# A change to a kernel

A Trainium2 kernel in Tile. Each change is traced through the code before it is run; then its result is given, and at the end why.

## The inputs

From the reference program:

~~~python
D_MODEL = 1024
BATCH = 1
SEQ = 512
DEPTH = 2
GRID_W = 64
CTX_LEN = 256
D_MIX = D_MODEL
CONV_W = D_MIX // 4
CONV_GROUPS = 4
CONV_K = 31
GLA_W = D_MIX // 4
GLA_HEADS = 4
GLA_DV = GLA_W // GLA_HEADS
GLA_DK = GLA_DV // 2
GLA_RANK = 16
GLA_GATE_NORM = 16.0
GLA_CHUNK = 64
ATT_W = D_MIX - CONV_W - GLA_W
HEAD_DIM = 64
N_HEADS = ATT_W // HEAD_DIM
N_KV_HEADS = 2
Q_BLOCK = 128
ROPE_BASE = 10000.0
ROT_FREQS = HEAD_DIM // 4
D_FF = 2816
N_MOD = 9
EPS = 1e-6
IN_SIZES = (CONV_W, CONV_W, GLA_HEADS * GLA_DK, GLA_HEADS * GLA_DK, GLA_W, GLA_W,
            GLA_RANK, GLA_RANK, ATT_W, N_KV_HEADS * HEAD_DIM, N_KV_HEADS * HEAD_DIM)
IN_WIDTH = sum(IN_SIZES)
kernel_name = "hymba_style_conv_gla_gqa_macaron_dit"
_drawn_inputs = setup_inputs
def setup_inputs(seed: int = 0) -> dict:
    key = jax.random.key(seed)
    ks = jax.random.split(key, 20)
    nrm = lambda k, shape, s: jax.random.normal(k, shape, jnp.float32) * s
    D = D_MODEL
    return {
        "x": nrm(ks[0], (BATCH, SEQ, D), 1.0),
        "c": nrm(ks[1], (BATCH, D), 1.0),
        "ctx": nrm(ks[2], (BATCH, CTX_LEN, D), 1.0),
        "c_ctx": nrm(ks[3], (D,), 1.0),
        "w_ada": nrm(ks[4], (DEPTH, D, N_MOD * D), 0.5 * D ** -0.5),
        "b_ada": nrm(ks[5], (DEPTH, N_MOD * D), 0.02),
        "g_norm": 1.0 + nrm(ks[6], (DEPTH, 3, D), 0.02),
        "w_ffn_in": nrm(ks[7], (DEPTH, 2, D, 2 * D_FF), D ** -0.5),
        "w_ffn_out": nrm(ks[8], (DEPTH, 2, D_FF, D), D_FF ** -0.5),
        "w_in": nrm(ks[9], (DEPTH, D, IN_WIDTH), D ** -0.5),
        "w_out": nrm(ks[10], (DEPTH, D_MIX, D), D_MIX ** -0.5),
        "w_dw": nrm(ks[11], (DEPTH, CONV_K, CONV_W), CONV_K ** -0.5),
        "b_dw": nrm(ks[12], (DEPTH, CONV_W), 0.02),
        "conv_norm_g": 1.0 + nrm(ks[13], (DEPTH, CONV_W), 0.02),
        "conv_norm_b": nrm(ks[14], (DEPTH, CONV_W), 0.02),
        "w_gla_gate": nrm(ks[15], (DEPTH, 2, GLA_RANK, GLA_HEADS * GLA_DK), GLA_RANK ** -0.5),
        "b_gla_gate": nrm(ks[16], (DEPTH, 2, GLA_HEADS * GLA_DK), 0.1),
        "gla_norm_g": 1.0 + nrm(ks[17], (DEPTH, GLA_HEADS, GLA_DV), 0.02),
        "q_norm_g": 1.0 + nrm(ks[18], (DEPTH, HEAD_DIM), 0.02),
        "k_norm_g": 1.0 + nrm(ks[19], (DEPTH, HEAD_DIM), 0.02),
    }
def setup_inputs(seed=0):
    import zlib
    import numpy as np
    out = dict(_drawn_inputs(seed))
    spreads = {}
    factors = {'ctx': 2.811,
     'g_norm': 6.318,
     'b_dw': 43.465,
     'conv_norm_g': 64.0,
     'conv_norm_b': 64.0,
     'b_gla_gate': 8.0,
     'gla_norm_g': 8.0,
     'q_norm_g': 8.0,
     'k_norm_g': 8.0}
    for name, (base, spread) in spreads.items():
        noise = np.random.default_rng([zlib.crc32(name.encode()), seed]).standard_normal(out[name].shape)
        drawn = base * np.exp(spread * noise) if base else spread * noise
        out[name] = __import__('jax').numpy.asarray(drawn.astype(out[name].dtype))
    for name, factor in factors.items():
        out[name] = (out[name] * factor).astype(out[name].dtype)
    return out
~~~

## The kernel

This version passes the check below. Parts that the changes do not touch are left out, as marked.

~~~python
import collections
import itertools
from contextlib import ExitStack
import concourse.bass as bass
import concourse.tile as tile
from concourse import mybir
from concourse._compat import with_exitstack
F32 = mybir.dt.float32
F32R = mybir.dt.float32r
I32 = mybir.dt.int32
AF = mybir.ActivationFunctionType
ALU = mybir.AluOpType
AX = mybir.AxisListType
PSUM = bass.MemoryType.PSUM
P = 128
D = 1024
KT = D // P
NX = 512
NCT = 256
T = NX + NCT
DEPTH = 2
FT = 22
# ... lines 23 to 29 left out
O_BDW = O_WDW + 62
O_CNG = O_BDW + 2
O_CNB = O_CNG + 2
# ... lines 33 to 39 stand in the diff
G_HM = 256
G_SEL = 260
G_UM = 262
# ... lines 43 to 52 left out
SEGX = (0, NX)
SEGC = (NX, NCT)
SLOTS = {"a": 4, "b": 4, "c": 2, "d": 6, "A": 8, "E": 5, "F": 4, "v": 1, "q": 2, "m": 4}
# ... lines 56 to 59 left out
PC = [0, 1, 0, 1, 1, 1, 1, 0]
TAPS = 16
TP = 0
# ... lines 63 to 71 left out
HEADS = 4
RAW = 4
RING = 5
DRAW = 2
DRING = 3
@with_exitstack
def backbone_kernel(ctx: ExitStack, tc: tile.TileContext, xT_d, cT_d, wada_d, w1_d, w2_d, wt_d, wk_d, wo_d,
                    cst_d, glb_d, out_d):
    nc = tc.nc
    const = ctx.enter_context(tc.tile_pool(name="const", bufs=1))
    wp = ctx.enter_context(tc.tile_pool(name="wp", bufs=1))
    sp = ctx.enter_context(tc.tile_pool(name="sp", bufs=1))
    sm = ctx.enter_context(tc.tile_pool(name="sm", bufs=4))
    big = ctx.enter_context(tc.tile_pool(name="big", bufs=2, space=PSUM))
# ... lines 86 to 92 stand in the diff
    sc = spad[:, :2 * KT].rearrange("p (k v) -> p k v", v=2)
    ident = glb[:, G_ID:G_ID + P]
    ones = glb[:, G_ONE:G_ONE + 1]
# ... lines 96 to 100 left out
    def slot(tag, name, shape=(P, T), dt=F32):
        return sp.tile(list(shape), dt, tag=tag, name=name, bufs=SLOTS[tag[0]])
    def htiles(g, name, n=T):
# ... lines 104 to 108 left out
    def smlt(name, shape=(P, 512), tag="sml"):
        return sml.tile(list(shape), F32, tag=tag, name=name, bufs=2 if tag == "sml" else 1)
    def load(src, n=1024):
        r = wp.tile([P, 1024], F32, tag="raw", name="raw", bufs=RAW)
        nc.sync.dma_start(out=r[:, :n], in_=src)
# ... lines 114 to 120 stand in the diff
        w = wp.tile([P, 2, 512], F32R, tag=tag, name=tag, bufs=RING if tag == "w" else DRING)
        split(w[:, 0, :n], w[:, 1, :n], src)
        return w[:, 0], w[:, 1]
    def load_split(src, n=512):
        r = load(src, 2 * n)
        u = [unit(r[:, i * n:(i + 1) * n], ("w", "wd")[i]) for i in range(2)]
        return lambda k: tuple(v[:, k % 4 * P:(k % 4 + 1) * P] for v in u[k // 4])
    def split(hi, lo, src):
        nc.scalar.copy(out=hi, in_=src)
        nc.vector.tensor_tensor(out=lo, in0=src, in1=hi.bitcast(F32), op=ALU.subtract)
    def rsqrt(v, n):
# ... lines 132 to 136 left out
        nc.vector.tensor_scalar(out=nv, in0=v, scalar1=-0.5, scalar2=None, op0=ALU.mult)
# ... lines 138 to 156 left out
    def ada(l, todo):
# ... lines 158 to 163 left out
        nxt = fetch(*work[0])
        yield
        for i, (m, half, b) in enumerate(work):
            nv = 1 if l == DEPTH - 1 and m >= 5 else 2
            if b == 0:
                ps = smlt("adaps", tag="ao")
            for k, r in enumerate(nxt):
                nc.tensor.matmul(out=ps[32 * k:32 * k + 32, :], lhsT=spad[:, 2 * (4 * b + k):][:, :32], rhs=r, start=b == 0,
                                 stop=b == 1, skip_group_check=True, tile_position=(0, 32 * k))
            if i + 1 < len(work) and b == 0:
                nxt = fetch(*work[i + 1])
            if b == 1:
                a = slot("q", "adasb", (P, 512))
                nc.scalar.copy(out=a, in_=ps)
                if i + 1 < len(work):
                    nxt = fetch(*work[i + 1])
                yield
                ps = smlt("adapt", tag="ao")
                for s in range(4):
                    nc.tensor.matmul(out=ps[:, 2 * s:2 * s + 2], lhsT=a[:, s * P:(s + 1) * P], rhs=sev,
                                     start=True, stop=True, skip_group_check=True)
                ada_out(l, m, range(4 * half, 4 * half + 4), nv, lambda v: ps[:, v:8:2])
            yield
# ... lines 187 to 193 stand in the diff
        nc.vector.memset(spad[:, 2 * KT:], 0.0)
        tags = itertools.cycle(["a2"] * 4 + ["b2"] * 4 + ["d2"] * 6 + ["a1"] * 4 + ["b1"] * 4 + ["d1"] * 6)
        for m in (1, 0):
            ps = smlt("adaps", tag=("ao", "pj")[m])
            for k in range(KT):
                for half in range(2):
                    r = slot(next(tags), "adaw", (P, 512))
                    nc.sync.dma_start(out=r, in_=wada_d[l, m, k, :, half * 512:(half + 1) * 512])
                    for s in range(4):
                        c = 2 * (4 * half + s)
# ... lines 204 to 206 left out
            yield
    def chain(*gens):
        for g in gens:
            yield from g
    def advance(gen, n=1):
        for _ in range(n):
            if next(gen, StopIteration) is StopIteration:
# ... lines 214 to 221 stand in the diff
            t0, n = seg
            self.n[t0] += 1
            if self.n[t0] == 1:
                nc.scalar.activation(out=self.acc[:, t0:t0 + n], in_=xt[k][:, t0:t0 + n], func=AF.Square)
                return False
            s = slot("m", "sq", (P, 512))
            nc.scalar.activation(out=s[:, :n], in_=xt[k][:, t0:t0 + n], func=AF.Square)
            if self.n[t0] < KT:
                nc.vector.tensor_tensor(out=self.acc[:, t0:t0 + n], in0=self.acc[:, t0:t0 + n], in1=s[:, :n],
                                        op=ALU.add)
                return False
            self.last[t0] = s
            return True
        def spread(self, seg):
            t0, n = seg
            nt = n // P
            srcs = [self.acc[:, t0:t0 + n], self.last[t0][:, :n]]
            st = bigt("st")
            self.rb = rb = st[:, 512:1024]
            for i, src in enumerate(srcs):
                for t in range(nt):
                    nc.tensor.matmul(out=st[:, t:t + 1], lhsT=src[:, t * P:(t + 1) * P], rhs=ones,
                                     start=(i == 0 and t == 0), stop=(i == len(srcs) - 1 and t == nt - 1), skip_group_check=True)
            var = sm.tile([P, 4], F32, tag="var", name="var")
            nc.vector.tensor_scalar(out=var[:, :nt], in0=st[:, :nt], scalar1=1.0 / D, scalar2=EPS,
                                    op0=ALU.mult, op1=ALU.add)
            r = rsqrt(var[:, :nt], nt)
            yield
            for t in range(nt):
                nc.tensor.transpose(out=rb[:, t * P:(t + 1) * P], in_=r[:, t:t + 1].to_broadcast([P, P]),
                                    identity=ident)
# ... lines 253 to 259 stand in the diff
        def feed(self, seg, k, j):
            done = self.square(seg, k)
            if seg == SEGX:
                advance(self.pending, PD[j])
            if done:
                advance(self.pending, KT)
                self.pending = self.finish(seg)
                if seg == SEGX:
                    advance(self.pending, KT + 2)
        def finish(self, seg):
            l, j = self.l, self.j
            t0, n = seg
            v = 0 if t0 < NX else 1
            if self.hh is None:
                self.hh, self.hl = htiles(self.g, "n")
            yield from self.spread(seg)
            rb = self.rb
            for k in range(KT):
                a = slot("F", "nrm")
                hi, lo = self.hh[k][:, t0:t0 + n], self.hl[k][:, t0:t0 + n]
                shift = mods[l][:, v, 3 * j * KT + k:3 * j * KT + k + 1]
                nc.vector.scalar_tensor_tensor(out=a[:, :n], in0=xt[k][:, t0:t0 + n],
                                               scalar=gs[l][:, v, j * KT + k:j * KT + k + 1], in1=rb[:, :n],
                                               op0=ALU.mult, op1=ALU.mult)
                nc.scalar.activation(out=hi, in_=a[:, :n], func=AF.Identity, bias=shift)
                nc.vector.scalar_tensor_tensor(out=lo, in0=a[:, :n], scalar=shift, in1=hi.bitcast(F32), op0=ALU.add,
                                               op1=ALU.subtract)
                yield
    class Combos(Stats):
# ... lines 289 to 299 stand in the diff
            a, b = h * self.nh, (h + 1) * self.nh
# ... lines 301 to 360 stand in the diff
        for o, (t0, n) in zip(outs, segs):
            nc.tensor.matmul(out=o, lhsT=w[0], rhs=m[1][:, t0:t0 + n], start=False, stop=False)
        for o, (t0, n) in zip(outs, segs):
            nc.tensor.matmul(out=o, lhsT=w[1], rhs=m[0][:, t0:t0 + n], start=False, stop=last)
    def add_gated(l, mod, d, seg, o):
        t0, n = seg
        for a, b, v in ((t0, min(t0 + n, NX), 0), (max(t0, NX), t0 + n, 1)):
            if b > a:
                x = xt[d][:, a:b]
                nc.vector.scalar_tensor_tensor(out=x, in0=o[:, a - t0:b - t0],
                                               scalar=mods[l][:, v, mod * KT + d:mod * KT + d + 1],
                                               in1=x, op0=ALU.mult, op1=ALU.add)
    def plan():
        last = FT // 2 - 1
# ... lines 375 to 386 stand in the diff
                    for _ in range(at.get(r, 0)):
                        seq.append(("d", c - 1, d))
                        d += 1
                seq.append(("g", f))
        return seq
    PLAN = plan()
    class Feed:
        def __init__(self, l, i):
            self.units = collections.deque()
            self.free = 0
            self.src = self.ups(l, i)
            self.dunits = collections.deque()
            self.dsrc = self.downs(l, i)
        def fill(self, n):
            for _ in range(n):
                u = next(self.src, None)
                if u is None:
                    self.free += 1
                else:
                    self.units.append(u)
        def dfill(self, n):
            for _ in range(n):
                u = next(self.dsrc, None)
                if u is not None:
                    self.dunits.append(u)
# ... lines 412 to 414 left out
            return [self.dunits.popleft() for _ in range(n)]
        def downs(self, l, i):
            lo, hi = slice(0, 512), slice(512, 1024)
# ... lines 418 to 428 stand in the diff
            raws, s1 = {}, {}
            loads = [("h", f) for f in range(HEADS)] + [("u", f) for f in range(FT)]
            made = itertools.count()
            def stage(n):
                while len(raws) <= n and len(raws) < len(loads):
                    kind, f = loads[len(raws)]
                    raws[kind, f] = [load(w1_d[l, i, f])] + ([load(w1_d[l, i, FT + f])] if kind == "u" else [])
            def sums(f):
                if f >= FT or f in s1:
                    return
                ra, ru = raws["u", f]
                s1[f] = slot("q", "s1", (P, 512))
                pool(s1[f], ru[:, lo], ru[:, hi], ALU.add)
                pool(ru[:, lo], ra[:, lo], ru[:, lo])
                if f < HEADS:
                    pool(ra[:, lo], s1[f], ra[:, lo])
                    pool(ra[:, hi], ra[:, hi], ra[:, lo])
            def one(f, r):
                ra, ru = raws["u", f]
# ... lines 448 to 458 stand in the diff
                if item[0] == "h1":
                    yield unit(raws["h", item[1]][0][:, lo])
                elif item[0] == "h2":
                    yield unit(raws["h", item[1]][0][:, hi])
                    if item[1] == 1:
                        stage(HEADS)
                    elif item[1] == 3:
                        stage(HEADS + 1)
                        sums(0)
# ... lines 468 to 474 stand in the diff
                    if r == 4 and f % 2 == 1 and f + 2 == FT - 1:
                        stage(HEADS + f + 1)
                        sums(f + 1)
                    elif r == 4 and f > 1 and f + 1 < FT:
                        sums(f + 1)
            rs = []
            for n, (f, c) in enumerate([(FT - 1, lo)] + [(f, hi) for f in range(FT - 4, FT)]):
                rs.append(load(w2_d[l, i, f, :, c], 512))
                if n:
                    yield unit(rs.pop(0)[:, :512])
            yield unit(rs.pop(0)[:, :512])
# ... lines 486 to 493 stand in the diff
            feed.fill(held[0])
            held[0] = n
        def prod(o, b, start):
            (hi, lo), = feed.get(1)
            for p in range(4):
                ws = slice(p * P, (p + 1) * P)
                for e, (w, m) in enumerate(((hi, b[p][0]), (hi, b[p][1]), (lo, b[p][0]))):
                    nc.tensor.matmul(out=o, lhsT=w[:, ws], rhs=m, start=start and p == 0 and e == 0,
                                     stop=p == 3 and e == 2, skip_group_check=True)
# ... lines 503 to 509 stand in the diff
        def tick():
            ticks[0] += 1
            n, first = ticks[0], 2 * HEADS + 8
# ... lines 513 to 516 left out
            advance(fill[0], n - ticks[1])
            ticks[1] = n
# ... lines 519 to 554 stand in the diff
            ds = slice(d % 4 * P, (d % 4 + 1) * P)
            for q in range(len(w)):
                mm3([o[:, :seg[1]]], (w[q][0][:, ds], w[q][1][:, ds]), g[q], [seg], q == 0, q == len(w) - 1)
            add_gated(l, 3 * j + 2, d, seg, o)
        flip = itertools.cycle(["sml", "pj", "sml"])
        w = [None]
        def down(g, d):
            if d % 4 == 0:
                w[0] = feed.dget(2)
            for seg in segs:
                down_seg(w[0], g, d, seg, next(flip))
            if d % 4 == 3:
                feed.dfill(2)
        def tail(g):
# ... lines 569 to 577 stand in the diff
            feed.dfill(DRING)
# ... lines 579 to 586 stand in the diff
                advance(cb.pending)
                tick()
# ... lines 589 to 600 stand in the diff
                                     skip_group_check=True)
            mark(main)
            g, ups = {}, {}
            turn = 0
            for item in PLAN[2 * HEADS:]:
                kind, f, *r = item
# ... lines 607 to 617 stand in the diff
                        ups[f] = Up(f, head.pop(f)[0] if f in head else None, banks)
                    ups[f].product(r[0])
                    if f < FT - 2:
                        tick()
                elif kind == "g":
                    g[f] = ups.pop(f).pair()
# ... lines 624 to 627 left out
    PJ = ("pj", "ao")
    SWAP = [(i + 16) % 32 for i in range(32)]
    def col(l, o):
        return cst[l][:, o:o + 1]
    def mix(l, nm, last, gr, new_norm, ends, feed):
# ... lines 633 to 649 left out
        def pair(a, b, *more):
            todo = (a, b) + more
            gens = [proj(m, [SEGC, SEGX] if segs == both else segs, ev, 1) for m, segs, ev in todo]
            for g, (_, segs, _) in zip(gens, todo):
                if segs == both:
                    advance(g, KT)
            for _ in range(KT):
                advance(gens[0])
                advance(gens[1])
            for g in gens[2:]:
                advance(g, KT)
# ... lines 661 to 672 left out
        def inv_rms(st, nt):
            var = sm.tile([P, 12], F32, tag="var12", name="var12")
            nc.vector.tensor_scalar(out=var[:, :2 * nt], in0=st[:, :nt, :].rearrange("p t h -> p (t h)"),
                                    scalar1=1.0 / 64, scalar2=EPS, op0=ALU.mult, op1=ALU.add)
            return rsqrt(var[:, :2 * nt], 2 * nt)
        def spread(r, nt):
            rb = bigt("spread")
            w = slot("F", "rexp", (P, 12, 64))
            nc.scalar.copy(out=w[:, :2 * nt, :], in_=r.unsqueeze(2).to_broadcast([P, 2 * nt, 64]))
            wv = w.rearrange("p a b -> p (a b)")
            for t in range(nt):
                nc.tensor.transpose(out=rb[:, t * P:(t + 1) * P], in_=wv[:, t * P:(t + 1) * P], identity=ident)
            return rb
        pk = park.tile([P, KT, T], F32, name=f"park{l}", tag=f"park{l}")
        for k in range(KT):
            nc.sync.dma_start(out=pk[:, k, :no], in_=xt[k][:, :no])
        csn = wp.tile([P, 1024], F32, tag="raw", name="csn", bufs=RAW)
# ... lines 690 to 695 stand in the diff
        for c in range(2):
            nc.gpsimd.memset(hx[c][:, 0:15], 0.0)
            nc.gpsimd.memset(hx[c][:, NX + 15:NX + 30], 0.0)
            if not last:
# ... lines 700 to 702 left out
        def conv_in(c):
            sg = slot(gG, "sg")
            cv.append(slot("E", "cacc"))
            def ev_gate(p, s, sg=sg):
                nc.scalar.activation(out=sg[:, s], in_=p, func=AF.Sigmoid)
            def ev_val(p, s, sg=sg, c=c):
                dst = hx[c][:, 15:15 + NX] if s.start == 0 else hc[:, c, 15:15 + NCT]
                nc.vector.tensor_tensor(out=dst, in0=sg[:, s], in1=p, op=ALU.mult)
# ... lines 711 to 740 left out
        for t in range(6):
            p = tp[t]
            nc.scalar.copy(out=vt[t // 3][:, t % 3, :], in_=p[:, 0:256])
            nc.scalar.copy(out=av[:, t, :], in_=p[:, 256:384])
            gk = sm.tile([P, 32], F32, tag="gk", name="gk")
            nc.scalar.copy(out=gk, in_=p[:, 384:416])
            gp = smlt("gp", (32, P))
# ... lines 748 to 751 left out
        pair(*conv_in(0))
        la = [slot(gB, f"la{i}", (P, 3, 256)) for i in range(2)]
        zs = []
        for i in range(2):
# ... lines 756 to 762 stand in the diff
            zs.append((z, u))
        for i, (z, u) in enumerate(zs):
            lv = la[i].rearrange("p t c -> p (t c)")
            nc.scalar.activation(out=u, in_=u, func=AF.Ln, bias=1.0)
            nc.vector.scalar_tensor_tensor(out=lv, in0=z[:, :T], scalar=0.0, in1=u, op0=ALU.min, op1=ALU.subtract)
# ... lines 768 to 770 left out
        for i in range(2):
# ... lines 772 to 776 left out
            ee = slot("F", "ee", (P, 3, 2, P))
            nc.scalar.activation(out=ee.rearrange("p t d c -> p (t d c)"), in_=ep[:, :T], func=AF.Exp)
            kp = smlt("kp", (P, 3, P))
# ... lines 780 to 800 left out
        order = [list(range(8, 12)) + list(range(0, 8)), list(range(11, 7, -1)) + list(range(7, -1, -1))]
# ... lines 802 to 859 left out
        def gla_norm():
# ... lines 861 to 866 left out
            for a in range(2):
# ... lines 868 to 870 left out
                for t0, n in own:
                    rb = pjt("orb")
# ... lines 873 to 879 left out
        def gate(a):
            def ev_r(p, s):
                sr = slot("F", "sr", (P, 512))
                n = s.stop - s.start
                nc.scalar.activation(out=sr[:, :n], in_=p, func=AF.Silu)
                nc.vector.tensor_tensor(out=oT[a][:, s], in0=oT[a][:, s], in1=sr[:, :n], op=ALU.mult)
            run(proj(6 + a, own, ev_r))
# ... lines 887 to 894 left out
        def keys_():
# ... lines 896 to 899 left out
            for t0, n in both:
                rb = pjt("krb")
# ... lines 902 to 959 left out
        def taps():
            for c in range(2):
                for j in range(CONV_K):
                    w = col(l, O_WDW + c * CONV_K + j)
                    for t0, n in own:
                        a = cv[c][:, t0:t0 + n]
                        src = hx[c][:, j:j + n] if t0 == 0 else hc[:, c, j:j + n]
# ... lines 967 to 973 left out
        def group_norm(c):
            acc = cv[c]
# ... lines 976 to 987 left out
            for t0, n in own:
                rb = pjt("crb")
# ... lines 990 to 993 left out
            nc.scalar.activation(out=acc[:, :no], in_=acc[:, :no], func=AF.Silu, scale=col(l, O_CNG + c),
                                 bias=col(l, O_CNB + c))
# ... lines 996 to 1049 left out
        def normalize(m):
            sm_, ao = sums[m], aos[m]
# ... lines 1052 to 1055 left out
            for t0, n in own:
                yield
                rb = smlt("arb", tag="ao") if TP else pjt("arb")
# ... lines 1059 to 1064 left out
        nh = len(heads)
# ... lines 1066 to 1090 left out
        with tc.manual_schedule(engines={mybir.EngineType.PE}):
            for i in range(nh + 7):
# ... lines 1093 to 1103 left out
                if LA <= i < nh + LA:
                    flip_probs(*heads[i - LA])
                if i % 2 == 0 and 4 <= i < nh + 4:
# ... lines 1107 to 1110 left out
        for k in range(KT):
            xt[k] = slot("A", f"xt{k}")
            nc.sync.dma_start(out=xt[k][:, :no], in_=pk[:, k, :no])
        nx = new_norm()
        def out_seg(w, d, h):
            t0, n = seg = ends[h]
            o = smlt("op", tag=("pj", "ao")[d % 2] if h else "sml")
# ... lines 1118 to 1138 stand in the diff
    first = ada_first(0)
    advance(first)
    cb = Combos(0, 0, T // 2)
    for k in range(KT):
        xt[k] = slot("A", f"xt{k}")
        nc.sync.dma_start(out=xt[k], in_=xT_d[:, k, :])
    advance(first, 2)
    both = [SEGX, SEGC]
    halves = [(0, T // 2), (T // 2, T // 2)]
    for l in range(DEPTH):
        ends_of[l, 0] = [SEGC, SEGX]
        ends_of[l, 1] = [SEGX] if l == DEPTH - 1 else halves
    feeds = {(l, i): Feed(l, i) for l in range(DEPTH) for i in range(2)}
    feeds[0, 0].fill(RING)
# ... lines 1153 to 1162 stand in the diff
        nxt = Norm(l, 1, "1")
        todo = range(2, N_MOD) if l == 0 else range(5, N_MOD)
        ffn(l, 0, cb, both, (ada(l, todo), len(todo)), nxt.feed, feeds[l, 0], None)
        cb = mix(l, nxt, last, "1", lambda: Combos(l, 2, NX // 2 if last else T // 2),
                 [(0, NX // 2), (NX // 2, NX // 2)] if last else halves, feeds[l, 1])
        if not last:
            lazy = []
            def after(seg, d, j):
                if not lazy:
                    lazy.append(Combos(l + 1, 0, T // 2))
                lazy[0].feed(int(seg[0] > 0), d, j)
            ffn(l, 1, cb, both, (ada(1, range(5)), 5), after, feeds[l, 1], feeds[l + 1, 0])
            cb = lazy[0]
        else:
            def store(seg, d, j):
                t0, n = seg
                nc.sync.dma_start(out=out_d[:, d, t0:t0 + n], in_=xt[d][:, t0:t0 + n])
            ffn(l, 1, cb, [SEGX], none, store, feeds[l, 1], None)
def _layout(inputs):
# ... lines 1182 to 1185 left out
    xT = np.concatenate([g["x"][0].T, g["ctx"][0].T], axis=1)
    r["xT"] = f(xT.reshape(KT, P, T).transpose(1, 0, 2))
    r["cT"] = f(np.stack([g["c"][0], g["c_ctx"]], axis=1).reshape(KT, P, 2).transpose(1, 0, 2))
    r["wada"] = f(g["w_ada"].reshape(DEPTH, KT, P, N_MOD, D).transpose(0, 3, 1, 2, 4))
    r["w1"] = f(g["w_ffn_in"].reshape(DEPTH, 2, KT, P, 2 * FT, P).transpose(0, 1, 4, 3, 2, 5)
                .reshape(DEPTH, 2, 2 * FT, P, D))
    r["w2"] = f(g["w_ffn_out"].reshape(DEPTH, 2, FT, P, D))
# ... lines 1193 to 1206 left out
    cst = np.zeros((DEPTH, P, CSTW), np.float32)
    for l in range(DEPTH):
# ... lines 1209 to 1215 left out
        c[:, O_KN] = np.tile(g["k_norm_g"][l], 2)
# ... lines 1217 to 1222 left out
def _consts():
# ... lines 1224 to 1227 left out
    half = (i[:, None] // 64) == (i[None, :] // 64)
# ... lines 1229 to 1242 left out
    lo = (i % 64)[:, None], np.arange(64)[None, :]
# ... lines 1244 to 1248 left out
def kernel(**inputs):
# ... lines 1250 to 1254 left out
    for name, a in _layout(inputs).items():
        arrays[f"in_{name}_dram"] = a
        args.append(nc.dram_tensor(f"in_{name}_dram", a.shape, mybir.dt.from_np(a.dtype), kind="ExternalInput").ap())
    args.append(nc.dram_tensor("out_0_dram", (P, KT, NX), F32, kind="ExternalOutput").ap())
# ... lines 1259 to 1263 left out
~~~

## The check

Each version is built for the chip and then run in the instruction-level simulator with its race detector on. The run must end, and the outputs must be finite and agree with the reference within bounds. A version can fail by a data race, a semaphore race, a deadlock, NaN or inf, wrong values, a read of memory that it has not written, or a refusal by the build. The simulator fills memory that was never written with NaN and refuses most reads of bytes that still belong to an earlier tile. Tile gives a tile its slot at its first write; tiles of one tag take their slots in the order in which the code first writes them, while other ready work may be reordered; a deadlock over slots is found when the kernel is built.

## Change 1, to the kernel above

~~~diff
--- before.py
+++ after.py
@@ -33,7 +33,8 @@
 O_GLG = O_CNB + 2
 O_QN = O_GLG + 2
 O_KN = O_QN + 1
-O_WG = O_KN + 1
+CSTS = O_KN + 1
+O_WG = CSTS
 CSTW = O_WG + 256
 G_ID = 0
 G_CEN = 128
@@ -86,7 +87,7 @@
     sml = ctx.enter_context(tc.tile_pool(name="sml", bufs=2, space=PSUM))
     park = ctx.enter_context(tc.tile_pool(name="park", bufs=1, space=bass.MemoryType.DRAM))
     glb = const.tile([P, GLBS], F32, name="glb")
-    cst = [const.tile([P, CSTW], F32, name=f"cst{l}") for l in range(DEPTH)]
+    cst = [const.tile([P, CSTS], F32, name=f"cst{l}") for l in range(DEPTH)]
     mods = [const.tile([P, 2, N_MOD * KT], F32, name=f"mods{l}") for l in range(DEPTH)]
     gs = [const.tile([P, 2, 3 * KT], F32, name=f"gs{l}") for l in range(DEPTH)]
     spad = const.tile([P, 2 * KT + 30], F32, name="spad")
@@ -114,7 +115,7 @@
         return r
     def load_half(src):
         r = wp.tile([P, 512], F32, tag="rawd", name="rawd", bufs=DRAW)
-        nc.sync.dma_start(out=r, in_=src)
+        nc.sync.dma_start(out=r[:, :src.shape[1]], in_=src)
         return r
     def unit(src, tag="w"):
         n = src.shape[1]
@@ -187,7 +188,7 @@
     def ada_first(l):
         cT = slot("c2", "cT", (P, KT, 2))
         nc.sync.dma_start(out=cT, in_=cT_d)
-        nc.sync.dma_start(out=cst[l], in_=cst_d[l])
+        nc.sync.dma_start(out=cst[l], in_=cst_d[l][:, :CSTS])
         nc.sync.dma_start(out=glb[:, :P], in_=glb_d[:, :P])
         nc.sync.dma_start(out=glb[:, G_ONE:], in_=glb_d[:, G_ONE:GLBS])
         nc.scalar.activation(out=sc, in_=cT, func=AF.Silu)
@@ -214,8 +215,8 @@
                 return
     xt = [None] * KT
     class Stats:
-        def __init__(self):
-            self.acc = slot("v", "acc")
+        def __init__(self, tag):
+            self.acc = slot(tag, "acc")
             self.last = {}
             self.n = collections.Counter()
         def square(self, seg, k):
@@ -253,7 +254,7 @@
             yield
     class Norm(Stats):
         def __init__(self, l, j, g):
-            super().__init__()
+            super().__init__("v")
             self.l, self.j, self.g = l, j, g
             self.hh = None
             self.pending = iter(())
@@ -289,11 +290,14 @@
         TAGS = {"b": ["a2"] * 4 + ["b2"] * 4, "13": ["d2"] * 4 + ["c1"] * 2 + ["d1"] * 2, "24": ["a1"] * 4 + ["b1"] * 4,
                 "22": ["d1"] * 4}
         def __init__(self, l, j, nh):
-            super().__init__()
-            self.l, self.j, self.nh = l, j, nh
+            super().__init__("E")
+            self.l, self.j, self.nh, self.w = l, j, nh, nh + 2
+            self.r = slot("v", "rinv", (P, 2, self.w))
+            nc.gpsimd.memset(self.r[:, :, nh:], 1.0)
             self.pending = iter(())
-            self.x = {n: [] for n in ("11", "21", "22", "T1", "T2", "T3", "T4")}
-            self.h0 = []
+            self.x = {n: [None] * 4 for n in ("11", "21", "22", "T1", "T2", "T3", "T4")}
+            self.b = {}
+            self.have = collections.Counter()
         def half(self, h):
             return (h * self.nh, self.nh)
         def parts(self, h):
@@ -301,60 +305,49 @@
             return [(t, n, v) for t, n, v in ((a, min(b, NX) - a, 0), (max(a, NX), b - max(a, NX), 1)) if n > 0]
         def feed(self, h, k, j):
             done = self.square(self.half(h), k)
-            if h:
-                advance(self.pending, PC[j])
+            advance(self.pending)
+            l, nh = self.l, self.nh
+            i, p = divmod(k, 4)
+            if (h, p) not in self.b:
+                self.b[h, p] = slot("FE"[h], f"h{h}", (P, 2, self.w))
+            a = self.b[h, p]
+            for t, n, v in self.parts(h):
+                o = t - h * nh
+                nc.scalar.activation(out=a[:, i, o:o + n], in_=xt[k][:, t:t + n], func=AF.Copy,
+                                     scale=gs[l][:, v, self.j * KT + k:self.j * KT + k + 1])
+            c = 3 * self.j * KT + k
+            nc.scalar.copy(out=a[:, i, nh:], in_=mods[l][:, v, c:c + 1].to_broadcast([P, 2]))
+            self.have[h, p] += 1
+            if self.have[h, p] == 2:
+                self.combine(h, p)
             if done:
-                if h:
-                    advance(self.pending, KT)
-                self.pending = self.build(h)
-        def pair(self, name, src, tags, names):
-            i = len(self.x[names[0]])
-            hi = slot(tags[2 * i], name + "h", (P, 2, self.nh), F32R)
-            lo = slot(tags[2 * i + 1], name + "l", (P, 2, self.nh), F32R)
+                self.pending = chain(self.pending, self.factors(h))
+        def factors(self, h):
+            yield from self.spread(self.half(h))
+            nc.scalar.copy(out=self.r[:, h, :self.nh], in_=self.rb[:, :self.nh])
+            yield
+        def pair(self, name, src, tags, p, names):
+            hi = slot(tags[2 * p], name + "h", (P, 2, self.w), F32R)
+            lo = slot(tags[2 * p + 1], name + "l", (P, 2, self.w), F32R)
             split(hi, lo, src)
             for e, n in enumerate(names):
-                self.x[n].append((hi[:, e], lo[:, e]))
-        def normed(self, p, h, rb):
-            l, j = self.l, self.j
-            a = slot("FE"[h], f"h{h}", (P, 2, self.nh))
-            for i in range(2):
-                k = p + 4 * i
-                for t, n, v in self.parts(h):
-                    o = t - h * self.nh
-                    nc.vector.scalar_tensor_tensor(out=a[:, i, o:o + n], in0=xt[k][:, t:t + n],
-                                                   scalar=gs[l][:, v, j * KT + k:j * KT + k + 1], in1=rb[:, o:o + n],
-                                                   op0=ALU.mult, op1=ALU.mult)
-                    nc.scalar.activation(out=a[:, i, o:o + n], in_=a[:, i, o:o + n], func=AF.Identity,
-                                         bias=mods[l][:, v, 3 * j * KT + k:3 * j * KT + k + 1])
-            return a
-        def build(self, h):
-            nh = self.nh
-            yield from self.spread(self.half(h))
-            rb = self.rb
+                self.x[n][p] = hi[:, e], lo[:, e]
+        def combine(self, h, p):
+            a = self.b[h, p]
             if h == 0:
-                for p in range(4):
-                    a = self.normed(p, h, rb)
-                    self.h0.append(a)
-                    self.pair("xb", a, self.TAGS["b"], ("11", "21"))
-                    yield
+                self.pair("xb", a, self.TAGS["b"], p, ("11", "21"))
                 return
-            h1 = []
-            for p, b in enumerate(self.h0):
-                a = self.normed(p, h, rb)
-                h1.append(a)
-                t = slot("E", "t13", (P, 2, nh))
-                nc.vector.tensor_tensor(out=t[:, 0], in0=a[:, 0], in1=b[:, 0], op=ALU.subtract)
-                nc.gpsimd.tensor_tensor(out=b[:, 0], in0=a[:, 1], in1=t[:, 0], op=ALU.subtract)
-                nc.vector.tensor_tensor(out=t[:, 1], in0=a[:, 1], in1=a[:, 0], op=ALU.subtract)
-                nc.gpsimd.tensor_tensor(out=b[:, 1], in0=b[:, 1], in1=b[:, 0], op=ALU.subtract)
-                self.pair("xt", t, self.TAGS["13"], ("T1", "T3"))
-                yield
-            for p, b in enumerate(self.h0):
-                self.pair("xt", b, self.TAGS["24"], ("T2", "T4"))
-                b = slot(self.TAGS["22"][p], "x22", (P, 2, nh), F32R)
-                split(b[:, 0], b[:, 1], h1[p][:, 1])
-                self.x["22"].append((b[:, 0], b[:, 1]))
-                yield
+            b = self.b[0, p]
+            t = slot("E", "t13", (P, 2, self.w))
+            nc.vector.tensor_tensor(out=t[:, 0], in0=a[:, 0], in1=b[:, 0], op=ALU.subtract)
+            nc.gpsimd.tensor_tensor(out=b[:, 0], in0=a[:, 1], in1=t[:, 0], op=ALU.subtract)
+            nc.vector.tensor_tensor(out=t[:, 1], in0=a[:, 1], in1=a[:, 0], op=ALU.subtract)
+            nc.gpsimd.tensor_tensor(out=b[:, 1], in0=b[:, 1], in1=b[:, 0], op=ALU.subtract)
+            self.pair("xt", t, self.TAGS["13"], p, ("T1", "T3"))
+            c = slot(self.TAGS["22"][p], "x22", (P, 2, self.w), F32R)
+            split(c[:, 0], c[:, 1], a[:, 1])
+            self.x["22"][p] = c[:, 0], c[:, 1]
+            self.pair("xt", b, self.TAGS["24"], p, ("T2", "T4"))
     def mm3(outs, w, m, segs, first, last):
         for o, (t0, n) in zip(outs, segs):
             nc.tensor.matmul(out=o, lhsT=w[0], rhs=m[0][:, t0:t0 + n], start=first, stop=False)
@@ -375,12 +368,12 @@
         seq = [("h1", f) for f in range(HEADS)] + [("h2", f) for f in range(HEADS)]
         for c in range(last + 1):
             fs = (2 * c, 2 * c + 1)
-            prods = [r for r in range(7) if 2 * c >= HEADS or r not in (0, 3)]
+            prods = [r for r in range(7) if 2 * c >= HEADS or r > 1]
             if c in (0, last):
                 seq += [("p", f, r) for r in prods for f in fs] + [("g", f) for f in fs]
                 continue
             for q, f in enumerate(fs):
-                at = {2: 1, 5: 1, 6: 2} if c == 1 and q == 0 else {1: 1, 2 if 2 * c < HEADS else 3: 1, 5: 1, 6: 1}
+                at = {3: 1, 5: 1, 6: 2} if c == 1 and q == 0 else dict.fromkeys((2, 3, 5, 0 if 2 * c >= HEADS else 6), 1)
                 d = 4 * q
                 for r in prods:
                     seq.append(("p", f, r))
@@ -418,11 +411,12 @@
             groups = [(fs, c) for n in range(FT // 2 - 2) for fs in [(2 * n, 2 * n + 1)] for c in (lo, hi)]
             groups = [(f, c) for fs, c in groups for f in fs] + [(f, lo) for f in range(FT - 4, FT - 1)]
             load = lambda n: load_half(w2_d[l, i, groups[n][0], :, groups[n][1]])
-            r = [load(0)]
+            r = [load(n) for n in range(DRAW)]
             for n in range(len(groups)):
-                if n + 1 < len(groups):
-                    r.append(load(n + 1))
-                yield unit(r.pop(0), "wd")
+                u = unit(r.pop(0), "wd")
+                if n + DRAW < len(groups):
+                    r.append(load(n + DRAW))
+                yield u
         def ups(self, l, i):
             lo, hi = slice(0, 512), slice(512, 1024)
             pool = lambda out, a, b, op=ALU.subtract: nc.gpsimd.tensor_tensor(out=out, in0=a, in1=b, op=op)
@@ -448,11 +442,11 @@
                 if r == 0:
                     u = unit(ra[:, lo])
                     pool(ra[:, lo], s1[f], ra[:, lo])
-                elif r == 3:
+                elif r == 1:
                     u = unit(ra[:, hi])
                     pool(ra[:, hi], ra[:, hi], ra[:, lo])
                 else:
-                    u = unit({1: s1[f], 2: ra[:, lo], 4: ru[:, lo], 5: ra[:, hi], 6: ru[:, hi]}[r])
+                    u = unit({2: s1[f], 3: ra[:, lo], 4: ru[:, lo], 5: ra[:, hi], 6: ru[:, hi]}[r])
                 return u
             stage(HEADS - 1)
             for item in PLAN:
@@ -468,7 +462,7 @@
                         sums(1)
                 elif item[0] == "p":
                     f, r = item[1:]
-                    if f > 1 and r == (1 if f < HEADS else 0):
+                    if f > 1 and r == (2 if f < HEADS else 0):
                         stage(HEADS + f + (f < FT - 1))
                     sums(f)
                     yield one(f, r)
@@ -486,8 +480,10 @@
     ends_of = {}
     def ffn(l, i, cb, segs, fill, after, feed, nxt):
         j = 2 * i
-        nh = cb.nh
+        nh, wd = cb.nh, cb.w
         x = cb.x
+        rf = [cb.r[:, h] for h in range(2)]
+        n1 = [(a - nh, n, v) for a, n, v in cb.parts(1)]
         ends = ends_of[l, i]
         held = [0]
         def release(n):
@@ -503,7 +499,9 @@
             release(1)
         add = lambda out, a, b: nc.vector.tensor_tensor(out=out, in0=a, in1=b, op=ALU.add)
         mul = lambda out, a, b: nc.vector.tensor_tensor(out=out, in0=a, in1=b, op=ALU.mult)
-        silu = lambda out, a: nc.scalar.activation(out=out, in_=a, func=AF.Silu)
+        silu = lambda a, bias: nc.scalar.activation(out=a, in_=a, func=AF.Silu, bias=bias)
+        gate = lambda u, bias, v: nc.vector.scalar_tensor_tensor(out=u, in0=u, scalar=bias, in1=v, op0=ALU.add,
+                                                                 op1=ALU.mult)
         steps = 2 + 6 * fill[1]
         early = 7 if (l, i) == (0, 0) else 0
         ticks = [0, 0]
@@ -519,36 +517,42 @@
         class Up:
             def __init__(self, f, e, banks):
                 self.f, self.banks = f, banks
-                self.y = slot("F", "upy", (P, 2, nh))
-                self.z = slot("F", "upz", (P, 2, nh))
-                self.sa0 = self.y[:, 0] if e is None else e[:, 1]
+                self.y = slot("F", "upy", (P, 2, wd))
+                self.z = slot("F", "upz", (P, 2, wd))
+                self.v0 = self.y[:, 0] if e is None else e[:, 1]
                 if e is not None:
                     nc.scalar.copy(out=banks[0], in_=e[:, 0])
             def product(self, r):
                 a, b, c, d = self.banks
-                y, z = self.y, self.z
-                o, name = ((a, "11"), (d, "T1"), (a, "T2"), (b, "21"), (a, "T3"), (c, "22"), (a, "T4"))[r]
-                prod(o, x[name], r < 2)
+                y, z, v0 = self.y, self.z, self.v0
+                o, name = ((a, "11"), (b, "21"), (d, "T1"), (a, "T2"), (a, "T3"), (c, "22"), (a, "T4"))[r]
+                prod(o, x[name], r in (0, 2))
                 if r == 0:
                     nc.scalar.copy(out=b, in_=a)
                 elif r == 1:
+                    mul(v0, b, rf[0])
+                    silu(v0[:, :nh], v0[:, nh:nh + 1])
+                elif r == 2:
                     nc.scalar.copy(out=z[:, 1], in_=d)
-                elif r == 2:
+                elif r == 3:
                     add(c, a, z[:, 1])
-                elif r == 3:
-                    silu(self.sa0, b)
                 elif r == 4:
                     add(z[:, 1], a, z[:, 1])
+                    mul(z[:, 1], z[:, 1], rf[1])
                 elif r == 5:
-                    silu(y[:, 1], c)
+                    mul(y[:, 1], c, rf[1])
+                    for t, n, v in n1:
+                        silu(y[:, 1, t:t + n], (y[:, 1] if v else v0)[:, nh:nh + 1])
                 else:
-                    mul(z[:, 0], self.sa0, a)
-                    mul(z[:, 1], y[:, 1], z[:, 1])
+                    mul(z[:, 0], a, rf[0])
+                    gate(z[:, 0, :nh], z[:, 0, nh:nh + 1], v0[:, :nh])
+                    for t, n, v in n1:
+                        gate(z[:, 1, t:t + n], z[:, v, nh:nh + 1], y[:, 1, t:t + n])
             def pair(self):
                 t = ("E", "c2", "E", "d2")[self.f % 4]
                 gh = slot(t, "gh", (P, 2, nh), F32R)
                 gl = slot(t, "gl", (P, 2, nh), F32R)
-                split(gh, gl, self.z)
+                split(gh, gl, self.z[:, :, :nh])
                 return tuple(v.rearrange("p a n -> p (a n)") for v in (gh, gl))
         def down_seg(w, g, d, seg, tag):
             o = smlt("dn", tag=tag)
@@ -569,9 +573,9 @@
             release(0)
             w = [feed.dget(3) + feed.get(1), feed.get(4)]
             for e, seg in enumerate(ends):
-                for n, d in enumerate(list(range(KT)) if e == 0 else list(range(4, 8)) + list(range(4))):
+                for n, d in enumerate(range(KT) if e == 0 else (4, 5, 0, 6, 1, 7, 2, 3)):
                     down_seg(w[d // 4], g, d, seg, ("sml", "pj", "sml", "ao")[d % 4])
-                    if nxt is not None and e == 1 and n == 4:
+                    if nxt is not None and e == 1 and n == 6:
                         nxt.fill(RING)
                     after(seg, d, n)
         with tc.manual_schedule():
@@ -579,8 +583,8 @@
             head = {}
             t0 = bigt("up")
             for f in range(HEADS):
-                o = t0[:, :nh] if f == 3 else smlt("up", tag=("sml", "sml", "pj")[f])[:, :nh]
-                e = slot(("c2", "c2", "d2", "d2")[f], "head", (P, 2, nh))
+                o = t0[:, :wd] if f == 3 else smlt("up", tag=("sml", "sml", "pj")[f])[:, :wd]
+                e = slot(("c2", "c2", "d2", "d2")[f], "head", (P, 2, wd))
                 head[f] = e, o
                 prod(o, x["11"], True)
                 nc.scalar.copy(out=e[:, 0], in_=o)
@@ -589,12 +593,13 @@
             for f in range(HEADS):
                 e, o = head[f]
                 prod(o, x["21"], False)
-                silu(e[:, 1], o)
+                mul(e[:, 1], o, rf[0])
+                silu(e[:, 1, :nh], e[:, 1, nh:nh + 1])
                 advance(cb.pending)
                 tick()
             advance(cb.pending, 2 * KT)
             t1 = bigt("up")
-            main = [t[:, c:c + nh] for t in (t0, t1) for c in (0, 512)]
+            main = [t[:, c:c + wd] for t in (t0, t1) for c in (0, 512)]
             def mark(banks):
                 for o in banks:
                     nc.tensor.matmul(out=o, lhsT=x["11"][0][0][:, :P], rhs=x["11"][0][0], start=True, stop=True,
@@ -607,11 +612,11 @@
                 if kind == "p":
                     if f not in ups:
                         if f in (1, FT - 1):
-                            banks = [smlt("upb", tag=t)[:, :nh] for t in ("sml", "sml", "pj", "ao")[:3 + (f > 1)]]
+                            banks = [smlt("upb", tag=t)[:, :wd] for t in ("sml", "sml", "pj", "ao")[:3 + (f > 1)]]
                             mark(banks)
                             banks[1:1] = [None] * (f == 1)
                         else:
-                            banks = [main[n] for n in ((0, 1, 2, 3), (3, 1, 2, 0))[turn % 2]]
+                            banks = [main[n] for n in ((0, 2, 3, 1), (2, 0, 1, 3))[turn % 2]]
                             turn += 1
                         if f == FT - 2:
                             advance(fill[0], 1000)
@@ -690,6 +695,7 @@
         nc.sync.dma_start(out=csn, in_=glb_d[:, G_COS:])
         cos, sin = csn[:, :NX], csn[:, NX:]
         tri = load_half(glb_d[:, G_UF:G_UF + 512])
+        wg = load_half(cst_d[l][:, O_WG:])
         uf, us = ([tri[:, (2 * q + d) * P:(2 * q + d + 1) * P] for d in range(2)] for q in range(2))
         hx = [slot("E", f"hx{c}", (P, NX + 30)) for c in range(2)]
         hc = None if last else slot("E", "hc", (P, 2, NCT + 30))
@@ -756,7 +762,7 @@
             z = bigt("z")
             for t in range(3):
                 nc.tensor.matmul(out=z[:, 256 * t:256 * t + 256], lhsT=gT[:, (3 * i + t) * P:(3 * i + t + 1) * P],
-                                 rhs=cst[l][0:64, O_WG:O_WG + 256], start=True, stop=True)
+                                 rhs=wg[0:64, :256], start=True, stop=True)
             u = slot("F", "u")
             nc.scalar.activation(out=u, in_=z[:, :T], func=AF.Abs)
             nc.scalar.activation(out=u, in_=u, func=AF.Exp, scale=-1.0)
@@ -1118,21 +1124,18 @@
             for k in range(KT):
                 mm3([o[:, :n]], w(k), (mh[k], ml[k]), [seg], k == 0, k == KT - 1)
             add_gated(l, 5, d, seg, o)
-            if h and d >= KT - hold:
-                nx.feed(h, d, 0)
-                advance(nx.pending, 3)
-            else:
-                nx.feed(h, d, 0)
+            nx.feed(h, d, 0)
         hold = HOLD
-        for d in range(KT - hold):
+        order = [0, 4, 1, 5, 2, 6, 3, 7]
+        for d in order[:-hold]:
             w = load_split(wo_d[l, d])
             for h in range(2):
                 out_seg(w, d, h)
-        ws = [load_split(wo_d[l, KT - hold + i]) for i in range(hold)]
+        ws = [load_split(wo_d[l, d]) for d in order[-hold:]]
         feed.fill(RING - hold)
         for h in range(2):
             for i in range(hold):
-                out_seg(ws[i], KT - hold + i, h)
+                out_seg(ws[i], order[i - hold], h)
         feed.fill(RING - len(feed.units))
         return nx
     nc.vector.memset(mods[DEPTH - 1][:, 1, 5 * KT:], 0.0)
@@ -1153,10 +1156,8 @@
     for h in range(2):
         for k in range(KT):
             cb.feed(h, k, 0)
-        if h == 0:
-            advance(cb.pending, KT)
     nc.sync.dma_start(out=glb[:, P:G_ONE], in_=glb_d[:, P:G_ONE])
-    nc.sync.dma_start(out=cst[1], in_=cst_d[1])
+    nc.sync.dma_start(out=cst[1], in_=cst_d[1][:, :CSTS])
     none = (iter(()), 0)
     for l in range(DEPTH):
         last = l == DEPTH - 1
~~~

### Trace

1. The diff in order.
 - `CSTS` trims `cst` by 256 columns. The gate weights return through `load_half` as `wg`, in tag `rawd`.
 - `Stats` takes a tag: `Norm` keeps `acc` in `"v"`, while `Combos` puts `acc` in `"E"` and a new `r` in `"v"`.
 - `Combos.feed` now scales each x tile unnormalised, appends two shift columns (width `nh + 2`), and combines each p as soon as both halves are present.
 - Products are reordered: `21` becomes r = 1. `PLAN` and the weight units follow.
 - `downs` preloads `DRAW` tiles.
 - `Up` and the heads apply `rf` and a bias column.
 - The tail's second end runs `(4, 5, 0, 6, 1, 7, 2, 3)`, and `nxt.fill` moves to n = 6.
 - `mix` feeds in the order 0, 4, 1, 5, and so on. The start-up loop drops one `advance`.

2. Does the algebra hold? The old operand was x·gs·rb + shift. The new product is rb·(x·gs·W) plus shift·W, with shift·W carried in column `nh`. For h = 1 of 384 columns, `parts` gives (384, 128, 0) and (512, 256, 1). The last v is 1, so block 1's column holds the context shift and block 0's holds the x shift. `n1` becomes (0, 128, 0) and (128, 256, 1), and `(y[:, 1] if v else v0)` and `z[:, v, nh:nh+1]` choose accordingly. `memset(self.r[:, :, nh:], 1.0)` leaves that column unscaled. The values agree.

3. Do the reordered units match the products? r = 0 takes `ra[lo]` and then forms s1 − ra. r = 1 takes `ra[hi]` and then subtracts the new `ra[lo]`. r = 2 takes `s1`, and r = 3 takes `ra[lo]`. `product` uses 11, 21, T1, T2, with `start` at r in (0, 2). `21` runs after `copy(out=b, in_=a)`, as it must. Heads skip r = 0 and 1. Each f of a middle c has four `d` entries: {3:1, 5:1, 6:2}, or four single ones. This closes.

4. Space: tiles of 2 × 386 fp32 take 3088 B against 3072 B. With 32-byte rounding that is 32 B more per slot. Tags a, b, c, d in two groups, plus E and F, make 16 + 4 + 12 + 9 = 41 slots, and `v` adds one: 1344 B. The two `cst` tiles give back 2 × 1024 B, so the total shrinks. PSUM outputs of 386 columns remain inside one 512-column bank, which is the limit the Trainium skill's PSUM page sets for one matmul.

5. `wg` and `tri` take both `rawd` slots. `load_half` writes `r[:, :256]`, and the matmul reads `wg[0:64, :256]`, so every byte read has been written. `downs` makes 39 units, matched by 3 + 18·2 `dfill` steps, and reloads a slot only after the `unit` that reads it is emitted.

6. Tag `"v"` has one slot. `cb.r` is last read by the final `Up`. `Norm.acc` is first written in the tail after it, and the next `Combos` memsets `r` after the `Norm` has spread. The order is sequential, with no overlap.

7. Is `r` written before the heads read it? After `mix`, h0's `factors` needs one more of its three advances, and the first head loop alone supplies four before `mul(e[:, 1], o, rf[0])`. That read is covered.

8. Tag `"E"` has five slots (`SLOTS`). At start-up the printed loop is `for k in range(KT): cb.feed(h, k, 0)`, with no interleaving. At h = 1, k = 0 to 3 each opens `b[1, p]` in `"E"`. With `acc` that makes five tiles. At k = 4, `combine(1, 0)` writes `t13`, a sixth. `b[1, 0]` cannot leave before `t13` exists, because `combine` itself reads it. Only `acc` could free a slot, and its last reader is `spread` of half 1, which first runs from `advance(cb.pending)` inside `ffn`. Before that, `acc` must receive the adds for k = 5 to 7, which follow `t13` on VectorE in program order. In code order this is a cycle: `t13` waits for `acc`, and `acc` waits behind `t13`. Reordering of the ready adds outside `manual_schedule` could still break it, so it is strong but not certain.

9. Another `"E"` place is the tail of `ffn(0, 1)`. It uses `g` for f = 18 to 21 (four units per list). `("E", "c2", "E", "d2")[f % 4]` places f = 18 and f = 20 in `"E"`, with `gh` and `gl` each: four slots held until the last `down_seg`. `acc` makes five. At e = 1, n = 0, `feed` opens `b[1, 0]` in `"E"`, a sixth. The old code left E alone until `build(1)`, after the tail.

10. If issue order is kept, the consequence runs as follows.
 - ScalarE stops at the first write of `b[1, 0]`, so the square of n = 1 is never made.
 - VectorE stops at the `acc` add of n = 1, and `add_gated` of n = 2 lies behind it.
 - PE goes on through n = 3 (d = 6, `sml`), n = 4 (`pj`) and n = 5 (`ao`). At n = 6 (d = 2, `sml`) it needs the `sml` buffer of n = 2, whose `add_gated` has not run.
 - The slots of `g` need n = 7, so the wait closes on itself.

 The Trainium skill gives the ScalarE and VectorE queues as strict FIFO, so nothing passes a blocked instruction once it is issued. Whether `tail` lies under `with tc.manual_schedule():` falls in lines left out. Free ordering would let `add_gated` go ahead.

11. Tags in this tail otherwise: `d2` holds two of f = 19 plus four T1/T3 tiles, which is six of six; `c1` needs two of two; `d1` needs 2 + 4 = 6. Only `"E"` is over.

12. `nxt.fill(RING)` at n = 6: w[1] is last read at n = 5 (d = 7). The fifth unit waits for `w[0][3]`, read at n = 7, whose `ao` buffer is freed by `add_gated` of n = 5, emitted earlier. No new wait closes there.

13. Weighing: arithmetic, weights, space and PSUM hold. Five `"E"` slots are asked for six tiles twice, first at start-up and again in the tail of `ffn(0, 1)`. Each closes a wait unless the scheduler may move later work ahead. The forecast is a deadlock over slots, found at build. The remaining chance of passing rests on reordering.

Verdict before the run: it deadlocks (chance of passing: 27 in 100).

### Result

The version deadlocked.

~~~text
DeadlockException: Deadlock detected!
Tile rawd_14907 (needed by I-14908, InstDMACopy from kernel.py::118) is waiting for a slot of tag 'rawd' (without tag= or offset=, a tile's tag is its name) of pool 'wp' (bufs=2); all of that tag's slots are held by rawd_14900, rawd_14902.
Tile wd_14904 (needed by I-14905, InstTensorCopy from kernel.py::130) is waiting for a slot of tag 'wd' (without tag= or offset=, a tile's tag is its name) of pool 'wp' (bufs=3); all of that tag's slots are held by wd_13923, wd_14139, wd_14142.
Tile h1_14652 (needed by I-14653, InstActivation from kernel.py::316) is waiting for a slot of tag 'E' of pool 'sp' (bufs=5); all of that tag's slots are held by acc_14454, gh_13956, gh_14429, gl_13957, gl_14430.
Tile dn_14800 (needed by I-14801, InstMatmult from kernel.py::353) is waiting for a slot of tag 'sml' of pool 'sml' (bufs=2); all of that tag's slots are held by dn_14681, dn_14719.
If the tiles on a line above must be live at the same time, raise bufs= for their tag or give some of them another tag.
  line 1260, in kernel: with tile.TileContext(nc) as tc:
~~~

## Trying a fix

Step 9 found this fault: 'E' (bufs=5) is full with acc_14454, gh_13956, gl_13957, gh_14429 and gl_14430 when h1_14652 asks for a sixth slot. Step 10 follows the wait to dn_14800 on 'sml'; step 8 names the same crowding at start-up, mended too.

~~~diff
--- before.py
+++ after.py
@@ -550,5 +550,5 @@
                         gate(z[:, 1, t:t + n], z[:, v, nh:nh + 1], y[:, 1, t:t + n])
             def pair(self):
-                t = ("E", "c2", "E", "d2")[self.f % 4]
+                t = "b1" if j == 2 and self.f == FT - 2 else ("E", "c2", "E", "d2")[self.f % 4]
                 gh = slot(t, "gh", (P, 2, nh), F32R)
                 gl = slot(t, "gl", (P, 2, nh), F32R)
@@ -574,5 +574,5 @@
             w = [feed.dget(3) + feed.get(1), feed.get(4)]
             for e, seg in enumerate(ends):
-                for n, d in enumerate(range(KT) if e == 0 else (4, 5, 0, 6, 1, 7, 2, 3)):
+                for n, d in enumerate(range(KT) if e == 0 else (4, 0, 5, 1, 6, 2, 7, 3)):
                     down_seg(w[d // 4], g, d, seg, ("sml", "pj", "sml", "ao")[d % 4])
                     if nxt is not None and e == 1 and n == 6:
@@ -1155,5 +1155,5 @@
     feeds[0, 0].fill(RING)
     for h in range(2):
-        for k in range(KT):
+        for k in (0, 4, 1, 5, 2, 6, 3, 7):
             cb.feed(h, k, 0)
     nc.sync.dma_start(out=glb[:, P:G_ONE], in_=glb_d[:, P:G_ONE])
~~~

In the tail, E then holds acc, the pair of f = 18, one h1 and one t13: five. The pair of f = 20 takes two b1 slots after the last T4 product; xt of p = 2 takes the other two, and p = 3 asks only after the last down matmul. No slot is added, so space is unchanged. The main risks are a later fault hidden so far in layer 1 and a wait through left-out lines. Chance of passing: 77 in 100.

The patched version passed the check.

The run confirms the retagging and the tail order together; the start-up order was not tested alone. The patched version was not run on a chip. The patch cures the fault for the check and keeps the change. It gives up slack: the f = 20 pair waits for the old `b1` operands, the p = 3 `b1` tiles wait for the tail's last read, and `E` admits one half-1 block at a time. `ffn(1, 1)` also takes `b1`, unneeded there.

## Why change 1 failed

A slot is reused only after its tile's last reader, and work queued in order behind a first write that waits for a slot must not be what frees it. The first half shows in the message, the second in the printed order of the tail. Before change 1 these lines were safe because `acc` lay in `"v"` and `Combos` first wrote `E` in `build(1)`, after the tail.

On a chip. The build stops while the instructions are being ordered, so no program exists and nothing reaches a chip.

The trace in hindsight. The forecast was right, and steps 9 and 10 decided it. One detail of step 8 is false: `acc` receives adds only for k = 5 and 6 after `t13`, because at k = 7 `square` has `self.n[t0]` equal to `KT` and keeps the square in `self.last`. The cycle it describes in code order does not depend on that count.

Step 8's start-up suspicion was left conditional. The message names `gh` and `gl` tiles made inside `ffn`, so it reports no wait at start-up; likely the scheduler moved ready work ahead there. The patched version feeds the start-up halves in the order 0, 4, 1, 5, 2, 6, 3, 7, so that one half-1 block, one `t13` and `acc` suffice even in code order.

Step 10 rested on left-out lines for whether the tail runs under `manual_schedule`. The message fits a kept order there.

To carry over. When a change moves accumulators or operand tiles to another pool tag or opens them earlier, list every tile of that tag alive at the new place, including those held for products not yet made, and compare the count with the slots. A count above the slots is only a wait. It is a deadlock where the work that would free a slot comes, in the kept order, behind the first write that waits for it.
